# A change to a kernel

A Trainium2 kernel in raw Bass. Each change is traced through the code before it is run; then its result is given, and at the end why.

## The inputs

From the reference program:

~~~python
D_MODEL = 1024
BATCH = 1
SEQ = 512
DEPTH = 2
MLA_HEADS = 4
MLA_Q_LORA = 256
MLA_KV_LORA = 128
MLA_D_NOPE = 128
MLA_D_ROPE = 64
MLA_D_V = 128
ROPE_THETA = 10000.0
DIFF_HEADS = 4
DIFF_D_QK = 64
DIFF_D_V = 2 * DIFF_D_QK
SSD_HEADS = 16
SSD_HEAD_DIM = 64
SSD_D_INNER = SSD_HEADS * SSD_HEAD_DIM
SSD_GROUPS = 4
SSD_STATE = 128
SSD_CONV = 4
SSD_CHUNK = 128
SSD_CONV_DIM = SSD_D_INNER + 2 * SSD_GROUPS * SSD_STATE
D_MIX = MLA_HEADS * MLA_D_V + DIFF_HEADS * DIFF_D_V + SSD_D_INNER
IN_SIZES = (MLA_Q_LORA, MLA_KV_LORA, MLA_D_ROPE,
            DIFF_HEADS * 2 * DIFF_D_QK, DIFF_HEADS * 2 * DIFF_D_QK, DIFF_HEADS * DIFF_D_V,
            SSD_D_INNER, SSD_CONV_DIM, SSD_HEADS)
N_IN = sum(IN_SIZES)
MOE_GROUPS = 4
MOE_EXPERTS_PER_GROUP = 8
N_EXPERTS = MOE_GROUPS * MOE_EXPERTS_PER_GROUP
MOE_TOP_K = 2
D_EXPERT = 512
MOE_BLOCK = 128
Q_BLOCK = 128
NORM_EPS = 1e-6
SUBLN_EPS = 1e-5
kernel_name = 'hybrid_mla_diff_ssd_hmoe'
~~~

The reference program's inputs, by name, type and shape:

~~~text
x: float32 [1, 512, 1024]
c: float32 [1, 1024]
positions: int32 [1, 512]
w_ada: float32 [2, 1024, 6144]
b_ada: float32 [2, 6144]
norm1_w: float32 [2, 1024]
w_in: float32 [2, 1024, 5072]
mla_q_norm_w: float32 [2, 256]
mla_w_uq: float32 [2, 256, 768]
mla_kv_norm_w: float32 [2, 128]
mla_w_ukv: float32 [2, 128, 1024]
diff_lambda: float32 [2, 4, 64]
diff_subln_w: float32 [2, 128]
ssd_conv_w: float32 [2, 4, 2048]
ssd_conv_b: float32 [2, 2048]
ssd_dt_bias: float32 [2, 16]
ssd_a_log: float32 [2, 16]
ssd_d: float32 [2, 16]
ssd_norm_w: float32 [2, 1024]
w_out: float32 [2, 2048, 1024]
norm2_w: float32 [2, 1024]
router_w_group: float32 [2, 1024, 4]
router_b_group: float32 [2, 4]
router_w_expert: float32 [2, 1024, 32]
router_b_expert: float32 [2, 32]
exp_w_gate: float32 [2, 32, 1024, 512]
exp_w_up: float32 [2, 32, 1024, 512]
exp_w_down: float32 [2, 32, 512, 1024]
final_norm_w: float32 [1024]
~~~

## The kernel

This version passes the check below. Parts that the changes do not touch are left out, as marked.

~~~python
import math
from contextlib import ExitStack
import numpy as np
import concourse.bass as bass
from concourse import mybir
F32 = mybir.dt.float32
F32R = mybir.dt.float32r
BF16 = mybir.dt.bfloat16
I32 = mybir.dt.int32
U32 = mybir.dt.uint32
ALU = mybir.AluOpType
ACT = mybir.ActivationFunctionType
AX = mybir.AxisListType.X
P = 128
T, D, L = 512, 1024, 2
TT, KT = T // P, D // P
NH = 4
# ... lines 18 to 21 left out
NG, NE_G = 4, 8
NE = NG * NE_G
# ... lines 24 to 30 left out
SLOPES = [2.0 ** (-8.0 / NH * (h + 1)) for h in range(NH)]
NB_MAX = 42
PAIRS_MAX = 20
NEXT_LAYER = 44
CH = 512
# ... lines 36 to 44 stand in the diff
    i = np.arange(P)
    c[:, C_ID:C_ID + P] = np.eye(P)
    c[:, C_U:C_U + P] = i[:, None] <= i[None, :]
    c[:, C_SU:C_SU + P] = i[:, None] < i[None, :]
    c[:, C_ONE:C_ONE + P] = 1.0
    c[:, C_CM + 384:C_CM + 512] = np.where(i[:, None] >= i[None, :], 0.0, NEG)
    c[:, C_D4:C_D4 + 4] = 4.0 - np.arange(4)
    c[:, C_D32:C_D32 + 32] = 32.0 - np.arange(32)
    c[:, C_E32:C_E32 + 32] = np.arange(32)
    c[:, C_K8:C_K8 + 8] = np.arange(8)
    inv = (1.0 / (np.float32(10000.0) ** (np.arange(0, DR, 2, dtype=np.float32) / np.float32(DR)))).astype(np.float32)
    c[:, C_INV] = np.tile(inv, 4)
# ... lines 57 to 62 stand in the diff
        pay[:, :, s, 0] = tok
# ... lines 64 to 70 stand in the diff
def numbered(names):
    return {n: k for k, n in enumerate(names)}
SSD_FILL = [(n, m) for n in ("DQ", "DK", "DV") for m in range(4)]
UNITS_A = 32
# ... lines 75 to 94 left out
CHUNKS = [("A", j) for j in range(4)] + [("I", j) for j in range(10)] + ["U"] + [("A", j) for j in range(4, 12)] \
    + [("O", j) for j in range(4)]
CHN = numbered(CHUNKS)
NCH = len(CHUNKS)
CHUNK_DMAS = {("I", 9): 3, "U": 7}
IN_COLS = [O_XBC, O_XBC + 512, O_XBC + 1024, O_XBC + 1536, O_Z, O_Z + 512, O_DQ, O_DK, O_DV, O_CQ]
def chunk_slot(n):
    return n + 2 if n < 4 else n % 2
def slot_count(n):
    return sum(16 * CHUNK_DMAS.get(CHUNKS[m], 1) for m in range(2, n + 1) if chunk_slot(m) == chunk_slot(n))
# ... lines 105 to 111 stand in the diff
                  exp_w_gate, exp_w_up, exp_w_down, final_norm_w,
                  k_const, k_pay, k_table, k_lam, k_eid, out, h2_rows, expert_rows, slot_table):
    with ExitStack() as ctx:
        at = {}
        def sb(name, shape, dt=F32):
            at[name] = (nc.sbuf_base + 31) // 32 * 32
            return ctx.enter_context(nc.sbuf_tensor(name, shape, dt))
        def sem(name):
            s = ctx.enter_context(nc.semaphore(name))
            layer_sems.append(s)
            return s
        def kept_sem(name):
            return ctx.enter_context(nc.semaphore(name))
        layer_sems = []
        RING = sb("ring", [P, 2, CHE])
        OV = sb("ov", [P, 4 * CHE])
        X = sb("x_sb", [P, TT, D])
        HT = sb("ht", [P, KT, T])
        MOD = sb("mod", [P, 6, D])
        YA = sb("ya", [P, 2, NH, T])
        F = sb("f_area", [P, 6144])
        TRIG = sb("trig", [P, T])
        CON = sb("con", [P, C_N])
        IDB = sb("ident_bf", [P, P], BF16)
        CMB = sb("causal_bf", [P, P], BF16)
        BC = sb("bc", [P, B_N])
        COLS = sb("cols", [P, R_N])
        MCOL = sb("mod_cols", [P, 2 * KT])
        COND = sb("cond", [P, KT])
        SM = sb("small", [P, 832])
        WDT = sb("w_dt", [P, KT, SH])
        WR = sb("w_router", [P, KT, NG + NE])
        PAY = sb("pay", [P, TT, 2, 4], I32)
        TBL = sb("tbl", [P, NB_MAX, 4], I32)
# ... lines 146 to 151 stand in the diff
            n = int(np.prod(shape))
            v = OV[:, at:at + n]
            return v if len(shape) == 1 else v.rearrange("p (a b) -> p a b", a=shape[0])
        def fa(at, *shape):
            n = int(np.prod(shape))
# ... lines 157 to 163 left out
        DQT, DKT = YA[:, 1], ov(14336, NH, T)
        DVT = YA[:, 0]
        CQT, CKVT, KPE, QN, QP, KN, VT = ov(0, 2, T), ov(1024, T), ov(1536, T), ov(2048, NH, T), ov(4096, NH, T), \
            ov(6144, NH, T), ov(8192, TT, T)
# ... lines 168 to 189 left out
        yaf = YA[:, :, :, :].rearrange("p a h t -> p (a h t)")
        htf = HT[:, :, :].rearrange("p k t -> p (k t)")
        HN_H, HN_L = rounded("hn_high", "ya", 0, KT, T), rounded("hn_low", "mod", 2 * D, KT, T)
        IN_H = [rounded(f"in_high{k}", "ov", 4096 + 2048 * k, 2048) for k in range(2)] + W_H[0:2]
        OUT_H = [rounded(f"out_high{k}", "ov", a, 4, CH) for k, a in enumerate((14336, 12288))]
        Y = [HT[:, 0:4], HT[:, 4:8], YA[:, 1], YA[:, 0]]
        Y_H = [rounded(f"y_high{k}", "f_area", 2048 * k, 4, T) for k in range(2)]
        Y_L = [rounded(f"y_low{k}", a, b, 4, T) for k, (a, b) in enumerate((("ht", 0), ("ht", 2048), ("ya", 2048), ("ya", 0)))]
        XG, YB = [MOD[:, 2], MOD[:, 3]], [htf[:, 3072:4096], MOD[:, 4]]
        GS, HH = htf[:, 2048:2560], htf[:, 2560:3072]
        XG_H, XG_L = ([rounded(f"x_{part}{s}", "ya", 2048 * s + 1024 * k, KT, P) for s in range(2)]
# ... lines 201 to 204 left out
        SEL = CON[:, C_SEL:C_SEL + 1]
        ID, UU, SU, ONE = (CON[:, a:a + P] for a in (C_ID, C_U, C_SU, C_ONE))
        def sm(at, *shape):
            n = int(np.prod(shape))
            v = SM[:, at:at + n]
            if len(shape) == 2:
                v = v.rearrange("p (a b) -> p a b", a=shape[0])
            return v
        SS, MS, RS = sm(0, TT), sm(4, TT), sm(8, TT)
        DTT, ADT, ACS, NACS, EACS, DEND, ETOT, STMP = (sm(16 + 64 * k, TT, SH) for k in range(8))
        ANEG = sm(528, SH)
        MX, NB_, SE, RR = sm(544, 4), sm(548, 4), sm(552, 4), sm(556, 4)
# ... lines 217 to 222 stand in the diff
        CROW = F[0:KT, 4096:4224]
        RM, RV, RP_, RW, R1, R2, R3, R4 = (sm(576 + 4 * k, TT) for k in range(8))
        GL, GE, PEN = sm(608, TT, NG), sm(624, TT, NG), sm(640, TT, NG)
        RROW = sm(656, 2 * TT)
        EL, LM, OH1, OH2, MM, POS, BLK, TMPE, ROWF = (YA[:, 1, k // 4, 128 * (k % 4):128 * (k % 4) + 128]
                                                      .rearrange("p (t e) -> p t e", t=TT) for k in range(9))
        OVE = YA[:, 1, 3, 32:64]
# ... lines 230 to 235 stand in the diff
        s_load = [sem(f"s_load{j}") for j in range(6)]
        s_par = sem("s_par")
        s_par2 = sem("s_par2")
        s_bada = sem("s_bada")
# ... lines 240 to 249 left out
        s_dch = sem("s_dch")
        s_ach = sem("s_ach")
        s_pch = sem("s_pch")
# ... lines 253 to 287 left out
        s_ya = sem("s_ya")
# ... lines 289 to 302 left out
        s_h2 = sem("s_h2")
# ... lines 304 to 307 left out
        s_ge = sem("s_ge")
        s_gf = sem("s_gf")
        s_oh = sem("s_oh")
        s_pp = sem("s_pp")
# ... lines 312 to 317 stand in the diff
        s_xh = sem("s_xh")
        s_xl = sem("s_xl")
        s_unit = sem("s_unit")
        s_hi = sem("s_hi")
# ... lines 322 to 333 left out
        s_ye = sem("s_ye")
        s_slot = [sem("s_slot0"), sem("s_slot1")]
        s_all = sem("s_all")
# ... lines 337 to 342 stand in the diff
        s_con = kept_sem("s_con")
        s_x0 = kept_sem("s_x0")
        s_pro = kept_sem("s_pro")
        s_proa = kept_sem("s_proa")
        s_prod = kept_sem("s_prod")
        s_ada = [kept_sem(f"s_ada{j}") for j in range(2)]
        s_ssx = kept_sem("s_ssx")
        s_msx = kept_sem("s_msx")
        s_rsx = kept_sem("s_rsx")
        s_prov = kept_sem("s_prov")
        s_fout = kept_sem("s_fout")
        s_fw = kept_sem("s_fw")
        s_fst = kept_sem("s_fst")
        s_tick = kept_sem("s_tick")
# ... lines 357 to 388 left out
        def unit_of(buf, v, half=None):
            if half is None:
                return buf[:, :].rearrange("p (k n) -> p k n", k=4)
            if v % UNITS < 8:
# ... lines 393 to 396 left out
        def in_half(buf, u):
            if u >= X_UNITS:
                return buf[:, (u % 2) * 2048:(u % 2 + 1) * 2048].rearrange("p (k n) -> p k n", k=4)
            return buf[:, :].rearrange("p (k n) -> p k n", k=KT)[:, :, (u % 2) * 256:(u % 2) * 256 + 256]
        def in_place(u):
            if u >= X_UNITS:
                return IN_H[2 + u % 2][:, :].rearrange("p (k n) -> p k n", k=4)
            return IN_H[u % 2][:, :].rearrange("p (k n) -> p k n", k=KT)
        def in_slot(u):
            return chunk_slot(CHN[("I", u // 2)])
        def down_bank(v):
            return PS[(5, 6, 7, 5)[v - 8]]
        def more_pairs(eng):
            eng.wait_ge(s_eid, 1)
            return eng.value_load(EID[0:1, 41:42], min_val=15, max_val=PAIRS_MAX - 1)
        @block.sync
        def _(sp):
            sp.dma_start(CON[:, :], k_const).then_inc(s_con, 16)
            sp.dma_start(CROW, c.rearrange("a (k p) -> (a k) p", p=P)).then_inc(s_con, 16)
            sp.dma_start(EID[:, :], k_eid).then_inc(s_con, 16)
# ... lines 417 to 419 left out
            def load_ada(layer, j):
                sp.dma_start(SLOT[2 + j].rearrange("p (k n) -> p k n", k=KT),
# ... lines 422 to 425 left out
            with sp.Fori(0, L) as l:
                def rows(w, o, n):
                    return w[bass.ds(l, 1), :, o:o + n].rearrange("a (k p) n -> p (a k) n", p=P)
                def load_chunk(n):
                    name, dst, landed = CHUNKS[n], SLOT[chunk_slot(n)], s_load[chunk_slot(n)]
                    if n >= 6:
                        sp.wait_ge(*last_group(n - 2))
                    tiles = dst.rearrange("p (k n) -> p k n", k=KT)
                    if name[0] == "A":
                        sp.dma_start(tiles, rows(w_ada, name[1] * CH, CH)).then_inc(landed, 16)
                    elif name == ("I", 9):
                        for a, b, o in ((0, 448, 0), (448, 480, 416), (480, 512, 384)):
                            sp.dma_start(tiles[:, :, a:b], rows(w_in, o, b - a)).then_inc(landed, 16)
                    elif name[0] == "I":
                        sp.dma_start(tiles, rows(w_in, IN_COLS[name[1]], CH)).then_inc(landed, 16)
                    elif name == "U":
                        uq = dst[:, 0:2048].rearrange("p (k h n) -> p k h n", k=2, h=NH)
                        for k in range(2):
                            src = mla_w_uq[bass.ds(l, 1), k * P:(k + 1) * P, :].rearrange("a p (h n) -> (a p) h n", h=NH)
                            for a, b, o in ((0, 192, 0), (192, 224, 160), (224, 256, 128)):
                                sp.dma_start(uq[:, k, :, a:b], src[:, :, o:o + b - a]).then_inc(landed, 16)
                        sp.dma_start(dst[:, 2048:3072],
                                     mla_w_ukv[bass.ds(l, 1)].rearrange("a p n -> (a p) n")).then_inc(landed, 16)
                    else:
                        j = name[1]
                        sp.dma_start(dst.rearrange("p (f n) -> p f n", f=4),
                                     w_out[bass.ds(l, 1), OUT_ROWS[j] * 512:(OUT_ROWS[j] + 1) * 512, :]
                                     .rearrange("a (f p) n -> p (a f) n", p=P)).then_inc(landed, 16)
                small = [(ROWS[R_NW1:R_NW1 + 8, :], norm1_w[bass.ds(l, 1)].rearrange("a (m p) -> (a m) p", p=P)),
                         (ROWS[R_BADA:R_BADA + 16, :], b_ada[bass.ds(l, 1), 0:2 * D].rearrange("a (m p) -> (a m) p", p=P)),
                         (ROWS[R_CW:R_CW + 64, :], ssd_conv_w[bass.ds(l, 1)].rearrange("a k (m p) -> (a k m) p", p=P)),
                         (ROWS[R_CB:R_CB + 16, :], ssd_conv_b[bass.ds(l, 1)].rearrange("a (m p) -> (a m) p", p=P)),
                         (ROWS[R_QN:R_QN + 2, :], mla_q_norm_w[bass.ds(l, 1)].rearrange("a (m p) -> (a m) p", p=P)),
                         (ROWS[R_KN:R_KN + 1, :], mla_kv_norm_w[bass.ds(l, 1)]),
                         (ROWS[R_SUB:R_SUB + 1, :], diff_subln_w[bass.ds(l, 1)]),
                         (BC[:, B_LAM:B_LAM + 256], diff_lambda[bass.ds(l, 1)].rearrange("a k d -> a (k d)").partition_broadcast(P)),
                         (WDT[:, :, :], rows(w_in, O_DT, SH)),
# ... lines 463 to 469 stand in the diff
                load_chunk(3)
                for k, (dst, src) in enumerate(small):
                    if 16 * k == N_PAR:
# ... lines 473 to 475 left out
                def load_bias(a, b):
                    sp.dma_start(MOD[:, a:b, :].rearrange("p a n -> p (a n)"),
                                 b_ada[bass.ds(l, 1), a * D:b * D].partition_broadcast(P)).then_inc(s_bada, 16)
# ... lines 479 to 486 left out
                sp.dma_start(NW2, norm2_w[bass.ds(l, 1)].partition_broadcast(P)).then_inc(s_late, 16)
                sp.dma_start(SNW, ssd_norm_w[bass.ds(l, 1)].partition_broadcast(P)).then_inc(s_late, 16)
                for n in range(8, NCH):
# ... lines 490 to 520 stand in the diff
                following = sp.value_load(EID[0:1, bass.ds(l + NEXT_LAYER, 1)], min_val=0, max_val=L - 1)
                for j in range(2):
                    load_ada(bass.ds(following, 1), j)
                sp.sem_inc(s_end, 1)
# ... lines 525 to 533 left out
            sp.wait_ge(s_fst, 16 * TT)
            for q in s_ada:
                sp.wait_ge(q, 16 * (L + 1))
        @block.gpsimd
# ... lines 538 to 543 stand in the diff
            rstd(RS, MS, TT, s_rsx)
            with pool.Fori(0, L) as l:
# ... lines 546 to 554 stand in the diff
                    pool.memset(XG[s], 0.0).then_inc(s_pch, 1)
                pool.wait_ge(s_pch, 2)
                pool.wait_ge(s_row, 1)
                for t in range(TT):
                    for s in range(2):
                        k = 2 * t + s
                        pool.indirect_dma_start(slot_table, bass.IndirectOffsetOnAxis(ap=ROWI[:, k:k + 1], axis=0), PAY[:, t, s, :], None,
                                                bounds_check=P * NB_MAX - 1, oob_is_err=False).then_inc(s_disp[k], 16)
                pool.wait_ge(s_tbl, 16)
                pool.wait_ge(s_h2st, 16 * TT)
                def gather(s):
                    pool.indirect_dma_start(XG[s], None, h2_rows, bass.IndirectOffsetOnAxis(ap=GIDX[s][:, 0:1], axis=0),
                                            bounds_check=T - 1, oob_is_err=False).then_inc(s_gd[s], 16)
                for s in range(2):
                    pool.tensor_copy(GIDX[s][:, :], TBL[:, s, 0:1].bitcast(U32)).then_inc(s_pch, 1)
                    pool.tensor_copy(SIDX[s][:, 0:3], TBL[:, s, 0:3].bitcast(U32)).then_inc(s_slot[s], 1)
                for s in range(2):
                    pool.wait_ge(s_pch, 3 + s)
                    gather(s)
                more = more_pairs(pool)
                def after(q, value):
                    pool.wait_ge(q, value)
                    pool.sem_inc(s_tick, 1)
                def gather_next(s, col, count):
                    pool.tensor_copy(GIDX[s][:, :], TBL[:, bass.ds(col, 1), 0:1].rearrange("p a b -> p (a b)").bitcast(U32)).then_inc(s_pch, 1)
                    after(s_pch, count + 1)
                    gather(s)
                def scatter(i, s):
                    after(s_ye, i * 4 + (2 * s + 3))
                    pool.indirect_dma_start(expert_rows, bass.IndirectOffsetOnAxis(ap=SIDX[s][:, 1:2], axis=0), YB[s], None,
                                            bounds_check=2 * T - 1, oob_is_err=False).then_inc(s_sd[s], 16)
                for s in range(2):
                    pool.wait_ge(s_xt, s + 1)
# ... lines 588 to 600 stand in the diff
                                         .rearrange("p a b -> p (a b)").bitcast(U32)).then_inc(s_slot[s], 1)
                for s in range(2):
                    after(s_slot[s], more + 1)
                    scatter(more, s)
                for s in range(2):
# ... lines 606 to 612 stand in the diff
                rstd(RS, MS, TT, s_rsx)
                pool.sem_inc(s_end, 1)
                after(s_clr, l + 1)
        @block.scalar
        def _(act):
            act.wait_ge(s_pro, 1)
            act.activation(COND[:, :], PS[2][:, 0:KT], ACT.Silu).then_inc(s_proa, 1)
# ... lines 620 to 626 left out
            with act.Fori(0, L) as l:
                chain = [0]
                def link(ins):
                    chain[0] += 1
                    ins.then_inc(s_ach, 1)
                    act.wait_ge(s_ach, chain[0])
# ... lines 633 to 656 left out
                def in_high(u):
                    if u % 2 == 0:
                        n = CHN[("I", u // 2)]
                        act.wait_ge(s_load[chunk_slot(n)], slot_count(n))
# ... lines 661 to 666 left out
                    act.activation(in_place(u), in_half(SLOT[in_slot(u)], u), ACT.Copy).then_inc(s_inh, 1)
                act.wait_ge(s_mcol, 4)
                in_high(0)
                for k in range(KT):
# ... lines 671 to 691 left out
                act.activation(ANEG, BC[:, B_ALOG:B_ALOG + SH], ACT.Exp)
# ... lines 693 to 779 left out
                def inputs_high(j):
                    if j >= 2:
                        act.wait_ge(s_ou, 2 * j - 2)
                        act.wait_ge(s_ya, 2 * NH)
                    act.activation(Y_H[j % 2][:, :, :], Y[j], ACT.Copy).then_inc(s_yh, 1)
                def out_high(v):
                    n = CHN[("O", v // 2)]
                    if v % 2 == 0:
                        act.wait_ge(s_load[n % 2], slot_count(n))
                    if v >= 2:
                        act.wait_ge(s_ou, v - 1)
                    act.activation(OUT_H[v % 2][:, :, :], out_half(SLOT[n % 2], v), ACT.Copy).then_inc(s_wh, 1)
                for u in range(UNITS_A + 4):
# ... lines 793 to 803 left out
                    if norm_at(u):
                        h = (u - 8) // 4
                        if h >= 1:
                            act.wait_ge(s_ya, h)
# ... lines 808 to 812 left out
                act.wait_ge(s_pv, 2 * NH)
# ... lines 814 to 833 left out
                act.wait_ge(s_ge, 1)
                act.activation(flat(GE), flat(GE), ACT.Exp).then_inc(s_gf, 1)
                act.wait_ge(s_ge, 2)
                act.activation(RW, RW, ACT.Exp).then_inc(s_gf, 1)
# ... lines 838 to 844 stand in the diff
                def rows_high(s, count):
                    act.wait_ge(s_xt, count)
                    act.activation(XG_H[s][:, 0:4, :], tiles4(PS[0]), ACT.Copy)
                    act.activation(XG_H[s][:, 4:8, :], tiles4(PS[1]), ACT.Copy).then_inc(s_xh, 1)
# ... lines 849 to 851 left out
                def gate(i, s):
                    act.wait_ge(s_unit, i * UNITS + (4 * s + 2))
# ... lines 854 to 873 left out
                more = more_pairs(act)
                rows_high(0, 1)
                with act.Fori(0, more) as i:
                    pair(i, True)
                pair(more, False)
# ... lines 879 to 886 left out
        def _(dve):
# ... lines 888 to 893 left out
            dve.tensor_copy(IDB[:, :], ID)
# ... lines 895 to 897 left out
            for t in range(TT):
                dve.tensor_tensor(F[:, 3 * T + t * P:3 * T + (t + 1) * P], posf[:, t * P:(t + 1) * P], ID, ALU.mult)
            olink(dve.tensor_scalar(angle, posf, CON[:, C_INV:C_INV + 1], None, ALU.mult))
            dve.tensor_reduce(POSQ, F[:, 3 * T:4 * T].rearrange("p (t q) -> p t q", t=TT), AX, ALU.add)
            olink(dve.tensor_scalar(turns, angle, 1.0 / (2 * math.pi), CON[:, C_PH:C_PH + 1], ALU.mult, ALU.add))
# ... lines 903 to 905 left out
            c2 = float(np.float32(np.round((2 * math.pi - c1) * 2 ** 22) / 2 ** 22))
            c3 = 2 * math.pi - c1 - c2
            for part in (c1, c2, c3):
                olink(dve.scalar_tensor_tensor(angle, turns, -part, angle, ALU.mult, ALU.add))
            olink(dve.tensor_scalar(turns[:, 0:1], CON[:, C_PH:C_PH + 1], 2 * math.pi, None, ALU.mult))
# ... lines 911 to 915 left out
            with dve.Fori(0, L) as l:
                chain = [0]
                def link(ins):
                    chain[0] += 1
                    ins.then_inc(s_dch, 1)
                    dve.wait_ge(s_dch, chain[0])
                def signal(ins, q, n=1):
                    link(ins)
                    dve.sem_inc(q, n)
# ... lines 925 to 929 left out
                for t in range(TT):
                    if t == 3:
                        dve.wait_ge(s_tr, TRN[("H", 0, 1)] + 1)
                    signal(dve.tensor_scalar(HR[t % 3], X[:, t, :], RS[:, t:t + 1], None, ALU.mult), s_hr)
                def ada_row(j):
                    bank, free, _ = acc_ready(("B", j))
                    row = MOD[:, j // 2, (j % 2) * CH:(j % 2 + 1) * CH]
                    signal(dve.tensor_tensor(row, bank[:, :], row, ALU.add), free)
                def in_low(u):
                    dve.wait_ge(s_inh, u + 1)
                    dve.tensor_tensor(in_half(W_L[in_slot(u)], u), in_half(SLOT[in_slot(u)], u), in_place(u).bitcast(F32),
# ... lines 941 to 945 left out
                link(dve.tensor_tensor(MCOL[:, :], PS[4][:, 0:2 * KT], COLS[:, R_BADA:R_BADA + 2 * KT], ALU.add))
                shift, scale = MCOL[:, 0:KT], MCOL[:, KT:2 * KT]
                link(dve.scalar_tensor_tensor(scale, scale, 1.0, COLS[:, R_NW1:R_NW1 + KT], ALU.add, ALU.mult))
# ... lines 949 to 951 left out
                for k in range(KT):
                    signal(dve.tensor_scalar(HT[:, k, :], HT[:, k, :], scale[:, k:k + 1], shift[:, k:k + 1], ALU.mult, ALU.add), s_hm)
# ... lines 954 to 957 left out
                normed_low(KT - 1)
                in_low(1)
                dve.wait_ge(s_par2, N_PAR2)
                lam = BC[:, B_LAM:B_LAM + 256]
# ... lines 962 to 967 stand in the diff
                        dve.wait_ge(s_sx, m - 1)
                    w = lambda k: COLS[:, R_CW + 16 * k + m:R_CW + 16 * k + m + 1]
                    link(dve.tensor_scalar(CV[m % 2], bank[:, :], w(SC - 1), COLS[:, R_CB + m:R_CB + m + 1], ALU.mult, ALU.add))
# ... lines 971 to 985 left out
                signal(dve.tensor_tensor(DTT, bank[:, 0:TT * SH].rearrange("p (t h) -> p t h", t=TT), per_chunk(BC[:, B_DTB:B_DTB + SH]), ALU.add), free)
# ... lines 987 to 989 left out
                signal(dve.scalar_tensor_tensor(ADT, DTT, -1.0, per_chunk(ANEG), ALU.mult, ALU.mult), s_adt)
                dve.wait_ge(s_dt2, 2)
                link(dve.tensor_tensor(LAM, LT[:, 0:1], LT[:, 1:2], ALU.subtract))
                link(dve.tensor_tensor(LAM, LAM, BC[:, B_LI:B_LI + 1], ALU.add))
                link(dve.tensor_tensor(SUBW, COLS[:, R_SUB:R_SUB + 1], BC[:, B_LI + 1:B_LI + 2], ALU.mult))
# ... lines 995 to 999 left out
                signal(dve.tensor_copy(flat(ETOT), tot), free)
# ... lines 1001 to 1009 left out
                def norm_chunk(cc):
                    dve.wait_ge(s_ssg, 2 * cc + 2)
                    signal(dve.tensor_scalar(MSG[:, cc, :], SSG[:, cc, :], 1.0 / 256, EPS, ALU.mult, ALU.add), s_msg)
# ... lines 1013 to 1016 left out
                    signal(ins, s_ynn)
                for cc in range(TT):
# ... lines 1019 to 1024 left out
                    for g in range(SG):
# ... lines 1026 to 1028 left out
                        signal(dve.tensor_tensor(MT[g % 2], MT[g % 2], cb, ALU.mult), s_mt)
# ... lines 1030 to 1033 left out
                        link(dve.tensor_tensor(heads(YT2, 8), heads(XS[:, cc, cols], 8), each(BC[:, B_D + 8 * hf:B_D + 8 * hf + 8], 8), ALU.mult))
# ... lines 1035 to 1042 left out
                        signal(dve.tensor_tensor(Z[:, cc, cols], YT1, Z[:, cc, cols], ALU.mult), s_yn)
# ... lines 1044 to 1056 left out
                for i in range(TT):
# ... lines 1058 to 1060 left out
                    link(dve.tensor_tensor(DIST[:, i, 0:n], DIST[:, i, 0:n], CON[:, C_CM + 512 - n:C_CM + 512], ALU.subtract))
# ... lines 1062 to 1114 left out
                def out_low(v):
                    slot = CHN[("O", v // 2)] % 2
                    dve.wait_ge(s_wh, v + 1)
                    dve.tensor_tensor(out_half(W_L[slot], v), out_half(SLOT[slot], v), OUT_H[v % 2][:, :, :].bitcast(F32), ALU.subtract).then_inc(s_wl, 1)
                dve.wait_ge(s_bada, 16)
                for u in range(UNITS_A + 4):
# ... lines 1121 to 1140 left out
                    if u == 8:
                        dve.wait_ge(s_crs, 2)
                        evacuated(dve, ("C", 2))
                        signal(dve.scalar_tensor_tensor(CKVT, CKVT, COLS[:, R_KN:R_KN + 1], CS[2], ALU.mult, ALU.mult), s_cn)
                    for name in fills(u - 1):
                        filled(name)
                    if values_at(u) and u >= 22:
                        h = (u - 22) // 4
                        dve.wait_ge(s_pv, NH + h + 1)
                        signal(dve.tensor_copy(YA[:, 0, h, :], PS[7][:, :]), s_ya)
# ... lines 1151 to 1161 left out
                def residual(t):
# ... lines 1163 to 1169 left out
                    signal(dve.tensor_tensor(X[:, t, :], X[:, t, :], H2R[t % 3], ALU.add), s_xr)
                def norm2(t):
                    dve.wait_ge(s_ss2, t + 1)
                    signal(dve.tensor_scalar(MS[:, t:t + 1], SS[:, t:t + 1], 1.0 / D, EPS, ALU.mult, ALU.add), s_ms)
                    dve.wait_ge(s_rs, t + 1)
                    link(dve.scalar_tensor_tensor(H2R[t % 3], X[:, t, :], RS[:, t:t + 1], MOD[:, 4], ALU.mult, ALU.mult))
                    signal(dve.tensor_tensor(H2R[t % 3], H2R[t % 3], MOD[:, 3], ALU.add), s_h2)
# ... lines 1177 to 1181 left out
                for t in range(TT):
                    dve.wait_ge(s_lg, t + 1)
                    dve.tensor_tensor(GL[:, t, :], PS[2 * t][:, 0:NG], BC[:, B_RB:B_RB + NG], ALU.add)
                    link(dve.tensor_tensor(EL[:, t, :], PS[2 * t][:, NG:NG + NE], BC[:, B_RB + NG:B_RB + NG + NE], ALU.add))
# ... lines 1186 to 1195 left out
                first_of_max(PEN, GL, RM, CON[:, C_D4:C_D4 + 4], NG)
                signal(dve.tensor_tensor(GE, GL, per_token(RM, NG), ALU.subtract), s_ge)
                link(dve.tensor_scalar(flat(PEN), flat(PEN), -1.0, -NEG, ALU.add, ALU.mult))
                by_group = lambda v: v.rearrange("p t (g e) -> p (t g) e", g=NG)
                link(dve.tensor_tensor(by_group(LM), by_group(EL),
                                       flat(PEN).rearrange("p (a b) -> p a b", b=1).broadcast_to([P, TT * NG, NE_G]), ALU.add))
                first_of_max(OH1, LM, R1, CON[:, C_D32:C_D32 + 32], NE)
                link(dve.scalar_tensor_tensor(flat(LM), flat(OH1), 2 * NEG, flat(LM), ALU.mult, ALU.add))
                first_of_max(OH2, LM, R2, CON[:, C_D32:C_D32 + 32], NE)
                signal(dve.tensor_tensor(RW, R2, R1, ALU.subtract), s_ge)
                signal(dve.tensor_tensor(MM, OH1, OH2, ALU.add), s_oh)
# ... lines 1207 to 1216 left out
                cnt = PS[1][0:NE, 64:65]
                for k, limit in enumerate((P, 2 * P, 3 * P)):
                    link(dve.tensor_scalar(OVT[:, k:k + 1], cnt, float(limit), None, ALU.is_gt))
                link(dve.tensor_tensor(OVT[:, 0:1], OVT[:, 0:1], OVT[:, 1:2], ALU.add))
                link(dve.tensor_tensor(OVT[:, 0:1], OVT[:, 0:1], OVT[:, 2:3], ALU.add))
                signal(dve.tensor_scalar(OVR, ONE[0:NE, :], OVT[:, 0:1], None, ALU.mult), s_ovt)
                link(dve.tensor_copy(flat(POS), PS[0][:, 0:TT * NE]))
                link(dve.tensor_scalar(flat(BLK), flat(POS), float(P), None, ALU.is_ge))
                for limit in (2 * P, 3 * P):
                    link(dve.scalar_tensor_tensor(flat(BLK), flat(POS), float(limit), flat(BLK), ALU.is_ge, ALU.add))
                link(dve.scalar_tensor_tensor(flat(ROWF), flat(BLK), -float(P), flat(POS), ALU.mult, ALU.add))
                e32 = per_entry(CON[:, C_E32:C_E32 + 32], NE)
                link(dve.tensor_tensor(TMPE, BLK, e32, ALU.subtract))
                dve.wait_ge(s_ov2, 1)
                link(dve.scalar_tensor_tensor(TMPE, TMPE, float(NE - 1), per_entry(PS[2][:, 0:NE], NE), ALU.add, ALU.add))
                link(dve.scalar_tensor_tensor(flat(TMPE), flat(BLK), 0.0, flat(TMPE), ALU.is_gt, ALU.mult))
                link(dve.tensor_tensor(TMPE, TMPE, e32, ALU.add))
                link(dve.scalar_tensor_tensor(flat(ROWF), flat(ROWF), float(NB_MAX), flat(TMPE), ALU.mult, ALU.add))
                chosen = YA[:, 1, 0, 256:512].rearrange("p (s n) -> p s n", s=2)
                picked = YA[:, 1, 2, 256:512]
                link(dve.tensor_tensor(picked.rearrange("p (s n) -> p s n", s=2), chosen,
                                       flat(ROWF).rearrange("p (a n) -> p a n", a=1).broadcast_to([P, 2, TT * NE]), ALU.mult))
                link(dve.tensor_reduce(RROW, picked.rearrange("p (k e) -> p k e", e=NE), AX, ALU.add))
                signal(dve.tensor_copy(ROWI[:, :].rearrange("p (t s) -> p s t", s=2), RROW.rearrange("p (s t) -> p s t", s=2)), s_row)
                link(dve.tensor_copy(OVE, PS[2][:, 64:64 + NE]))
                row0 = lambda v, n: v.rearrange("p (a e) -> p a e", a=1).broadcast_to([1, 8, n])
# ... lines 1243 to 1254 stand in the diff
                    slot, half, kind = unit_matrix(v % UNITS)
                    dve.wait_ge(s_hi, i * UNITS + (v + 1))
                    dve.tensor_tensor(unit_of(W_L[slot], v, half), unit_of(SLOT[slot], v, half),
                                      unit_of(W_H[v % 4], v).bitcast(F32), ALU.subtract).then_inc(s_lo, 1)
# ... lines 1259 to 1262 left out
                def hidden(i, s):
                    dve.wait_ge(s_gs, i * 2 + (s + 1))
                    dve.wait_ge(s_unit, i * UNITS + (4 * s + 4))
                    weight = TBL[:, bass.ds(i * 2 + s, 1), 2:3].rearrange("p a b -> p (a b)").bitcast(F32)
                    dve.scalar_tensor_tensor(HH, PS[3][:, :], weight, GS, ALU.mult, ALU.mult).then_inc(s_hh, 1)
# ... lines 1268 to 1270 left out
                def output_half(i, v):
# ... lines 1272 to 1274 left out
                    dve.wait_ge(s_unit, i * UNITS + (v + 1))
# ... lines 1276 to 1306 left out
                with dve.Fori(0, more) as i:
                    pair(i, True)
                pair(more, False)
                for t in range(TT):
                    dve.wait_ge(s_cmb[t], 16)
                    link(dve.tensor_tensor(CB[t][:, 0:D], CB[t][:, 0:D], CB[t][:, D:2 * D], ALU.add))
                    signal(dve.tensor_tensor(X[:, t, :], X[:, t, :], CB[t][:, 0:D], ALU.add), s_res)
# ... lines 1314 to 1318 left out
            dve.wait_ge(s_rsx, L + 1)
# ... lines 1320 to 1323 left out
        def _(pe):
            pe.wait_ge(s_con, 80)
            pe.transpose(PS[2][:, 0:KT], CROW, ID[0:KT, 0:KT]).then_inc(s_pro, 1)
            pe.wait_ge(s_proa, 2)
            ln = dict(start=True, stop=True)
            with pe.Fori(0, L) as l:
# ... lines 1330 to 1339 left out
                def chunk(name):
                    n = CHN[name]
                    if n < 2:
                        pe.wait_ge(s_ada[n], l * 16 + 16)
                        return SLOT[chunk_slot(n)]
                    pe.wait_ge(s_load[chunk_slot(n)], slot_count(n))
                    return SLOT[chunk_slot(n)]
                def tile_of(v, t):
                    return v[:, t * P:(t + 1) * P]
                def turn(bank, blocks, done):
                    for j, v in enumerate(blocks):
                        ins = pe.transpose(bank[:, j * P:(j + 1) * P], v, ID)
# ... lines 1352 to 1360 left out
                def ada_sum(j):
                    bank = begin(("B", j))
                    pe.wait_ge(s_mrow, j + 1)
                    pe.matmul(bank[:, :], SEL.broadcast_to([P, P]), APS[j % 2], **ln).then_inc(s_acc, 1)
# ... lines 1365 to 1392 left out
                pe.transpose(bank[:, 0:R_N], ROWS, ID[0:R_N, 0:R_N]).then_inc(s_tr, 1)
# ... lines 1394 to 1441 left out
                pe.matmul(bank[:, TT * SH:2 * TT * SH], ONE, flat(ADT), **ln).then_inc(s_acc, 1)
                bank = begin_tr("AT")
                pe.wait_ge(s_acs, 1)
                pe.transpose(bank[0:TT * SH, 0:P], flat(ACS), ID).then_inc(s_tr, 1)
# ... lines 1446 to 1510 left out
                def values(h):
# ... lines 1512 to 1516 left out
                    if h:
                        pe.wait_ge(s_ya, h)
# ... lines 1519 to 1521 left out
                def diff_scores(u):
# ... lines 1523 to 1525 left out
                    for m in range(2):
                        b, rows = 2 * (u % 2) + m, slice(64 * m, 64 * m + 64)
                        ins = pe.matmul(PS[2 + b][:, 0:(i + 1) * P], DQT[rows, h, i * P:(i + 1) * P], DKT[rows, h, 0:(i + 1) * P], **ln)
                    ins.then_inc(s_sc, 1)
                def mla_scores(u):
# ... lines 1531 to 1544 left out
                    pe.matmul(tile_of(out_, i), CMB[:, :], IDB[:, :], start=False, stop=True).then_inc(s_sc, 1)
                def latent(name):
# ... lines 1547 to 1558 left out
                    else:
                        bank = begin(name)
                        pe.matmul(bank[:, :].rearrange("p (h n) -> p h n", h=NH), tile_of(CKVT, h), ukv[:, :, P:2 * P], **ln).then_inc(s_acc, 1)
# ... lines 1562 to 1573 left out
                def fill_attention(name):
# ... lines 1575 to 1583 left out
                    elif kind == "Y":
                        pe.wait_ge(s_ynn, m // 2 + 1)
                        turn(begin(name), [tile_of(Z[:, m // 2, :], 4 * (m % 2) + k) for k in range(4)], s_acc)
# ... lines 1587 to 1595 left out
                for u in range(UNITS_A + 4):
# ... lines 1597 to 1600 left out
                    if norm_at(u):
# ... lines 1602 to 1604 left out
                        pe.matmul(bank[:, :], ONE, SQB, **ln).then_inc(s_acc, 1)
# ... lines 1606 to 1612 left out
                def turn_normed(t):
                    pe.wait_ge(s_h2, t + 1)
                    for q in range(2):
                        for k in range(4):
                            ins = pe.transpose(tile_of(PS[2 * t + q], k), tile_of(H2R[t % 3], 4 * q + k), ID)
# ... lines 1618 to 1622 left out
                pe.wait_ge(s_ya, 2 * NH)
                def out_group(j, t, q):
                    slot = CHN[("O", j)] % 2
                    w_h, w_l = OUT_H[q], out_half(W_L[slot], q)
                    for f in range(4):
                        first, last = j == 0 and f == 0, j == 3 and f == 3
                        y_h, y_l = (tile_of(v[:, f, :], t) for v in (Y_H[j % 2], Y_L[j]))
# ... lines 1630 to 1651 left out
                def logits(t):
                    pe.wait_ge(s_ntf, t + 1)
                    for k in range(KT):
                        ins = pe.matmul(PS[2 * t][:, 0:NG + NE], tile_of(H2T[:, k, :], t), WR[:, k, :], start=(k == 0), stop=(k == KT - 1))
# ... lines 1656 to 1662 left out
                for t in range(TT):
                    for before in range(t):
                        pe.matmul(PS[0][:, t * NE:(t + 1) * NE], ONE, MM[:, before, :], start=(before == 0), stop=False)
                    pe.matmul(PS[0][:, t * NE:(t + 1) * NE], SU, MM[:, t, :], start=(t == 0), stop=True)
                for t in range(TT):
                    ins = pe.matmul(PS[1][0:NE, 64:65], MM[:, t, :], ONE[:, 0:1], start=(t == 0), stop=(t == TT - 1))
                ins.then_inc(s_pp, 1)
                pe.wait_ge(s_ovt, 1)
# ... lines 1671 to 1683 stand in the diff
                    pe.wait_ge(s_lo, i * UNITS + (v + 1))
                    w_h, w_l = unit_of(W_H[v % 4], v), unit_of(W_L[slot], v, half)
                    if kind == "in":
                        bank, t_h, t_l = PS[2 + v // 2 % 2], XG_H[s][:, 4 * half:4 * half + 4, :], XG_L[s][:, 4 * half:4 * half + 4, :]
# ... lines 1688 to 1691 left out
                        pe.matmul(bank[:, :], t_h[:, k, :], w_h[:, k, :], start=(first and k == 0), stop=False)
                        pe.matmul(bank[:, :], t_h[:, k, :], w_l[:, k, :], start=False, stop=False)
                        ins = pe.matmul(bank[:, :], t_l[:, k, :], w_h[:, k, :], start=False, stop=(last and k == 3))
                    ins.then_inc(s_unit, 1)
# ... lines 1696 to 1702 stand in the diff
                    unit(i, 0)
                    unit(i, 1)
                    turn_rows(i, 1)
                    unit(i, 2)
# ... lines 1707 to 1726 left out
                with pe.Fori(0, more) as i:
                    pair(i, True)
                pair(more, False)
# ... lines 1730 to 1732 left out
INS = ["x", "c", "positions", "w_ada", "b_ada", "norm1_w", "w_in", "mla_q_norm_w", "mla_w_uq", "mla_kv_norm_w", "mla_w_ukv",
       "diff_lambda", "diff_subln_w", "ssd_conv_w", "ssd_conv_b", "ssd_dt_bias", "ssd_a_log", "ssd_d", "ssd_norm_w",
       "w_out", "norm2_w", "router_w_group", "router_b_group", "router_w_expert", "router_b_expert",
       "exp_w_gate", "exp_w_up", "exp_w_down", "final_norm_w"]
def kernel(**inputs):
# ... lines 1738 to 1740 left out
    arrays = {f"in_{name}": np.ascontiguousarray(inputs[name]) for name in INS}
# ... lines 1742 to 1750 left out
~~~

## The check

Each version is built for the chip and then run in the instruction-level simulator with its race detector on. The run must end, and the outputs must be finite and agree with the reference within bounds. A version can fail by a data race, a semaphore race, a deadlock, NaN or inf, wrong values, a read of memory that it has not written, or a refusal by the build. The simulator fills memory that was never written with NaN and refuses most reads of bytes that still belong to an earlier tile.

## Change 1, to the kernel above

~~~diff
--- before.py
+++ after.py
@@ -36,9 +36,10 @@
 CHE = KT * CH
 C_ID, C_U, C_SU, C_ONE, C_CM = 0, 128, 256, 384, 512
 C_D4, C_D32, C_E32, C_K8, C_INV, C_PH, C_HALF, C_SEL = 1024, 1028, 1060, 1092, 1100, 1101, 1102, 1103
-C_N = 1104 + 2
+C_PART = 1104
+C_N = 1106
 B_DTB, B_ALOG, B_D, B_RB, B_LAM, B_LI = 0, 16, 32, 48, 84, 340
-B_N = 342
+B_N = 343
 R_CW, R_CB, R_QN, R_KN, R_SUB, R_NW1, R_BADA, R_N = 0, 64, 80, 82, 83, 84, 92, 108
 def shape_constants():
     c = np.zeros((P, C_N), np.float32)
@@ -57,6 +58,7 @@
     c[0:64, C_PH], c[64:96, C_PH], c[96:128, C_PH] = 0.25, 0.5, 0.0
     c[:, C_HALF] = -0.5
     c[::32, C_SEL] = 1.0
+    c[:, C_PART] = i
     pay = np.zeros((P, TT, 2, 4), np.int32)
     tok = np.arange(TT)[None, :] * P + i[:, None]
     for s in range(2):
@@ -64,7 +66,7 @@
         pay[:, :, s, 1] = 2 * tok + s
     table = np.zeros((P, NB_MAX, 4), np.int32)
     table[:, :, 0:2] = 1 << 20
-    lam = np.array([[0.8 - 0.6 * math.exp(-0.3 * l), 1.0 - (0.8 - 0.6 * math.exp(-0.3 * l))] for l in range(L)], np.float32)
+    lam = np.array([[0.8 - 0.6 * math.exp(-0.3 * l), 1.0 - (0.8 - 0.6 * math.exp(-0.3 * l)), l * NE * P] for l in range(L)], np.float32)
     eids = (np.arange(48, dtype=np.int32) % NE)[None, :]
     eids[0, NEXT_LAYER:NEXT_LAYER + L] = [min(l + 1, L - 1) for l in range(L)]
     return {"k_const": c, "k_pay": pay.reshape(P, -1), "k_table": table.reshape(P, -1), "k_lam": lam, "k_eid": eids}
@@ -105,7 +107,6 @@
 UNITS = 12
 def unit_matrix(v):
     return (v // 2 + 2) % 6, v % 2, ("in", "out")[v >= 8]
-SLOT_BASE = [slot_count(max(m for m in range(NCH) if chunk_slot(m) == s)) for s in range(6)]
 def hybrid_kernel(nc, x, c, positions, w_ada, b_ada, norm1_w, w_in, mla_q_norm_w, mla_w_uq, mla_kv_norm_w, mla_w_ukv,
                   diff_lambda, diff_subln_w, ssd_conv_w, ssd_conv_b, ssd_dt_bias, ssd_a_log, ssd_d, ssd_norm_w,
                   w_out, norm2_w, router_w_group, router_b_group, router_w_expert, router_b_expert,
@@ -146,6 +147,8 @@
         EID = sb("eid", [1, 48], I32)
         ROWI = sb("row_idx", [P, 8], U32)
         GIDX = [sb(f"gidx{s}", [P, 1], U32) for s in range(2)]
+        WROW = sb("weight_rows", [P, 40], U32)
+        WIDX = [sb(f"widx{m}", [P, 1], U32) for m in range(6)]
         SIDX = [sb(f"sidx{s}", [P, 4], U32) for s in range(2)]
         SLOT = [RING[:, 0, :], RING[:, 1, :]] + [OV[:, j * CHE:(j + 1) * CHE] for j in range(4)]
         def ov(at, *shape):
@@ -217,6 +220,7 @@
         LAM, LT, SUBW = sm(560, 1), sm(561, 2), sm(563, 1)
         SSG, MSG, RSG = (sm(768 + 16 * k, TT, SG) for k in range(3))
         POSQ = sm(816, TT)
+        PROW = sm(820, 1)
         ACST = F[0:TT * SH, 5376:5504]
         LPR = F[:, 5120:5248]
         ROWS = F[0:R_N, 5504:5632]
@@ -230,6 +234,7 @@
         OVR = YA[0:32, 1, 3, 128:256]
         OVT = YA[0:32, 1, 3, 256:260]
         NPF = YA[0:1, 1, 3, 264:280]
+        EROW = YA[0:1, 1, 3, 280:320]
         KCMP = YA[0:1, 1, 2, 256:512].rearrange("p (k e) -> p k e", k=8)
         BANKS = ctx.enter_context(nc.psum_tensor("banks", [P, 8, 512], F32))
         PS = [BANKS[:, b, :] for b in range(8)]
@@ -312,6 +317,10 @@
         s_ovt = sem("s_ovt")
         s_ov2 = sem("s_ov2")
         s_eid = sem("s_eid")
+        s_erow = sem("s_erow")
+        s_ebc = sem("s_ebc")
+        s_wrow = sem("s_wrow")
+        s_first = sem("s_first")
         s_row = sem("s_row")
         s_tbl = sem("s_tbl")
         s_xt = sem("s_xt")
@@ -337,6 +346,7 @@
         s_cmb = [sem(f"s_cmb{t}") for t in range(TT)]
         s_gd = [kept_sem("s_gd0"), kept_sem("s_gd1")]
         s_sd = [kept_sem("s_sd0"), kept_sem("s_sd1")]
+        s_wd = [kept_sem(f"s_wd{j}") for j in range(6)]
         s_disp = [kept_sem(f"s_disp{k}") for k in range(8)]
         s_end = kept_sem("s_end")
         s_clr = kept_sem("s_clr")
@@ -463,7 +473,7 @@
                          (WR[:, :, 0:NG], rows(router_w_group, 0, NG)),
                          (WR[:, :, NG:], rows(router_w_expert, 0, NE))]
                 for at, n, w in ((B_DTB, SH, ssd_dt_bias), (B_ALOG, SH, ssd_a_log), (B_D, SH, ssd_d),
-                                 (B_RB, NG, router_b_group), (B_RB + NG, NE, router_b_expert), (B_LI, 2, k_lam)):
+                                 (B_RB, NG, router_b_group), (B_RB + NG, NE, router_b_expert), (B_LI, 3, k_lam)):
                     small.append((BC[:, at:at + n], w[bass.ds(l, 1)].partition_broadcast(P)))
                 assert 16 * len(small) == N_PAR + N_PAR2
                 load_chunk(2)
@@ -490,31 +500,14 @@
                     load_chunk(n)
                     if n == CHN[("I", 7)]:
                         load_bias(2, 6)
-                def load_expert(m, e):
-                    slot, kind = (m + 2) % 6, (0, 1, 0, 1, 2, 2)[m]
-                    w = (exp_w_gate, exp_w_up, exp_w_down)[kind][bass.ds(l, 1), bass.ds(e, 1)]
-                    sp.dma_start(SLOT[slot].rearrange("p (k n) -> p k n", k=4 if kind == 2 else KT),
-                                 w.rearrange("a b (k p) n -> p (a b k) n", p=P)).then_inc(s_load[slot], 16)
-                sp.wait_ge(s_ya, 2 * NH)
-                for m in range(3):
-                    load_expert(m, (0, 0, 1)[m])
                 for t in range(TT):
                     sp.wait_ge(s_h2, t + 1)
                     sp.dma_start(h2_rows[t * P:(t + 1) * P, :], H2R[t % 3]).then_inc(s_h2st, 16)
                     sp.wait_ge(s_h2st, 16 * (t + 1))
-                for m in (4, 5, 3):
-                    load_expert(m, (0, 1, 1)[(4, 5, 3).index(m)])
                 for q in s_disp:
                     sp.wait_ge(q, 16)
                 sp.dma_start(TBL[:, :, :].rearrange("p k w -> p (k w)"),
                              slot_table.rearrange("(p k) w -> p (k w)", p=P)).then_inc(s_tbl, 16)
-                more = more_pairs(sp)
-                with sp.Fori(0, more) as i:
-                    e = [sp.value_load(EID[0:1, bass.ds(i * 2 + (2 + s), 1)], min_val=0, max_val=NE - 1) for s in range(2)]
-                    for m in range(6):
-                        s = (0, 0, 1, 1, 0, 1)[m]
-                        sp.wait_ge(s_unit, i * UNITS + (2 * m + 2))
-                        load_expert(m, e[s])
                 sp.wait_ge(s_all, 1)
                 for t in range(TT):
                     sp.dma_start(CB[t], expert_rows[t * 2 * P:(t + 1) * 2 * P, :].rearrange("(p s) d -> p (s d)", s=2)).then_inc(s_cmb[t], 16)
@@ -538,6 +531,7 @@
         def _(pool):
             pool.wait_ge(s_con, 80)
             half = CON[:, C_HALF:C_HALF + 1]
+            gate_rows, up_rows, down_rows = (w.rearrange("l e (p k) n -> (l e p) (k n)", p=P) for w in (exp_w_gate, exp_w_up, exp_w_down))
             def rstd(dst, src, n, done):
                 pool.tensor_tensor(dst, src, half.broadcast_to([P, n]), ALU.pow).then_inc(done, 1)
             pool.wait_ge(s_msx, 1)
@@ -546,9 +540,20 @@
                 for cc in range(TT):
                     pool.wait_ge(s_msg, cc + 1)
                     rstd(RSG[:, cc, :], MSG[:, cc, :], SG, s_rsg)
+                def load_expert(m, rows):
+                    slot, w = (m + 2) % 6, (gate_rows, up_rows, gate_rows, up_rows, down_rows, down_rows)[m]
+                    pool.indirect_dma_start(SLOT[slot], None, w, bass.IndirectOffsetOnAxis(ap=rows, axis=0),
+                                            bounds_check=L * NE * P - 1, oob_is_err=False).then_inc(s_wd[slot], 16)
+                pool.wait_ge(s_first, 1)
+                pool.wait_ge(s_ya, 2 * NH)
+                for m in range(3):
+                    load_expert(m, WROW[:, m // 2:m // 2 + 1])
                 for t in range(TT):
                     pool.wait_ge(s_ms, t + 1)
                     rstd(RS[:, t:t + 1], MS[:, t:t + 1], 1, s_rs)
+                pool.wait_ge(s_h2, TT)
+                for m in (4, 5, 3):
+                    load_expert(m, WROW[:, (0, 0, 1, 1, 0, 1)[m]:(0, 0, 1, 1, 0, 1)[m] + 1])
                 pool.wait_ge(s_tblini, 32)
                 pool.wait_ge(s_oh, 1)
                 for s in range(2):
@@ -588,13 +593,27 @@
                     pool.tensor_copy(GIDX[s][:, :], TBL[:, 2 + s, 0:1].bitcast(U32)).then_inc(s_pch, 1)
                     pool.wait_ge(s_pch, 5 + s)
                     gather(s)
+                def load_next(i, m):
+                    s = (0, 0, 1, 1, 0, 1)[m]
+                    after(s_unit, i * UNITS + (2 * m + 2))
+                    pool.tensor_copy(WIDX[m][:, :], WROW[:, bass.ds(i * 2 + (2 + s), 1)]).then_inc(s_pch, 1)
+                    return s
+                def landed_index(i, k, m):
+                    after(s_pch, i * 8 + k)
+                    load_expert(m, WIDX[m][:, :])
+                pool.wait_ge(s_wrow, 1)
                 with pool.Fori(0, more) as i:
+                    for m in range(5):
+                        load_next(i, m)
+                        landed_index(i, 7 + m, m)
                     after(s_xt, i * 2 + 3)
-                    gather_next(0, i * 2 + 4, i * 2 + 6)
+                    gather_next(0, i * 2 + 4, i * 8 + 11)
                     scatter(i, 0)
                     scatter(i, 1)
+                    load_next(i, 5)
+                    landed_index(i, 13, 5)
                     after(s_xt, i * 2 + 4)
-                    gather_next(1, i * 2 + 5, i * 2 + 7)
+                    gather_next(1, i * 2 + 5, i * 8 + 13)
                     for s in range(2):
                         after(s_sd[s], i * 16 + 16)
                         pool.tensor_copy(SIDX[s][:, 0:3], TBL[:, bass.ds(i * 2 + (2 + s), 1), 0:3]
@@ -606,7 +625,7 @@
                     after(s_sd[s], more * 16 + 16)
                     after(s_gd[s], more * 16 + 32)
                 pool.sem_inc(s_all, 1)
-                for q in (*s_gd, *s_sd, *s_disp):
+                for q in (*s_gd, *s_sd, *s_disp, *s_wd):
                     pool.dma_reset(range(q.num, q.num + 1))
                     pool.sem_clear(q)
                 after(s_msx, l + 2)
@@ -838,7 +857,7 @@
                 def high(i, v):
                     slot, half, kind = unit_matrix(v % UNITS)
                     if half == 0:
-                        act.wait_ge(s_load[slot], i * 16 + (SLOT_BASE[slot] + 16 * (1 + v // UNITS)))
+                        act.wait_ge(s_wd[slot], i * 16 + 16 * (1 + v // UNITS))
                     if v >= 4:
                         act.wait_ge(s_unit, i * UNITS + (v - 3))
                     act.activation(unit_of(W_H[v % 4], v), unit_of(SLOT[slot], v, half), ACT.Copy).then_inc(s_hi, 1)
@@ -962,6 +981,8 @@
                 for k in range(2):
                     link(dve.tensor_tensor(LPR[:, 64 * k:64 * k + 64], lam[:, 128 * k:128 * k + 64], lam[:, 128 * k + 64:128 * k + 128], ALU.mult))
                 signal(dve.tensor_reduce(LT, LPR.rearrange("p (k d) -> p k d", k=2), AX, ALU.add), s_lam)
+                link(dve.tensor_scalar(PROW, CON[:, C_PART:C_PART + 1], BC[:, B_LI + 2:B_LI + 3], None, ALU.add))
+                signal(dve.tensor_scalar(WROW[:, 0:32], CON[:, C_E32:C_E32 + 32], float(P), PROW, ALU.mult, ALU.add), s_first)
                 for m in range(16):
                     bank, free, _ = acc_ready(("X", m))
                     if m >= 2:
@@ -1243,12 +1264,14 @@
                 link(dve.tensor_tensor(KCMP, row0(OVE[0:1, :], NE),
                                        CON[0:1, C_K8:C_K8 + 8].rearrange("p (k a) -> p k a", a=1).broadcast_to([1, 8, NE]), ALU.is_le))
                 link(dve.tensor_reduce(NPF[:, 0:8], KCMP, AX, ALU.add))
-                link(dve.tensor_scalar(EID[0:1, 32:40], NPF[:, 0:8], float(NE - 1), None, ALU.min))
+                signal(dve.tensor_scalar(EROW[:, 0:8], NPF[:, 0:8], float(NE - 1), None, ALU.min), s_erow)
                 over = PS[2][0:1, 128:129]
                 link(dve.tensor_scalar(NPF[:, 8:9], over, 0.0, 15.0, ALU.is_gt, ALU.add))
                 for limit in (2.0, 4.0, 6.0):
                     link(dve.scalar_tensor_tensor(NPF[:, 8:9], over, limit, NPF[:, 8:9], ALU.is_gt, ALU.add))
                 signal(dve.tensor_copy(EID[0:1, 41:42], NPF[:, 8:9]), s_eid)
+                dve.wait_ge(s_ebc, 1)
+                dve.tensor_scalar(WROW[:, 32:40], PS[2][:, 192:200], float(P), PROW, ALU.mult, ALU.add).then_inc(s_wrow, 1)
                 more = more_pairs(dve)
                 dve.sem_inc(s_ye, 1)
                 def low(i, v):
@@ -1671,13 +1694,17 @@
                 pe.matmul(PS[2][:, 0:NE], OVR, SU[0:NE, 0:NE], **ln)
                 pe.matmul(PS[2][:, 64:64 + NE], OVR, UU[0:NE, 0:NE], **ln)
                 pe.matmul(PS[2][:, 128:129], OVR, ONE[0:NE, 0:1], **ln).then_inc(s_ov2, 1)
+                pe.wait_ge(s_erow, 1)
+                pe.matmul(PS[2][:, 192:200], ONE[0:1, :], EROW[:, 0:8], **ln).then_inc(s_ebc, 1)
                 more = more_pairs(pe)
                 def turn_rows(i, s):
                     pe.wait_ge(s_gd[s], i * 16 + 16)
                     for q in range(2):
                         for k in range(4):
-                            ins = pe.transpose(tile_of(PS[q], k), tile_of(XG[s], 4 * q + k), ID)
+                            ins = pe.transpose(tile_of(PS[q], k), every_nth(XG[s], KT, 4 * q + k), ID)
                     ins.then_inc(s_xt, 1)
+                def every_nth(v, n, k):
+                    return v.rearrange("p (d k) -> p k d", k=n)[:, k, :]
                 def unit(i, v):
                     slot, half, kind = unit_matrix(v)
                     s = v // 4 % 2 if kind == "in" else (v - 8) // 2
@@ -1696,7 +1723,7 @@
                 def turn_hidden(i, s):
                     pe.wait_ge(s_hh, i * 2 + (s + 1))
                     for k in range(4):
-                        ins = pe.transpose(tile_of(PS[4], k), tile_of(HH, k), ID)
+                        ins = pe.transpose(tile_of(PS[4], k), every_nth(HH, 4, k), ID)
                     ins.then_inc(s_htp, 1)
                 def pair(i, ahead):
                     pe.wait_ge(s_xl, i * 2 + 1)
~~~

### Trace

1. The diff, in order.
 - Constants: `C_PART` = 1104 stays inside the same `C_N` = 1106; `B_N` grows to 343; `k_lam` gets a third column `l * NE * P`. `SLOT_BASE` goes.
 - Storage: new `WROW` [128,40] U32, six `WIDX` [128,1] U32, `PROW` = sm(820,1), `EROW` = YA[0:1,1,3,280:320].
 - Semaphores: new `s_erow`, `s_ebc`, `s_wrow`, `s_first`, and six kept `s_wd`.
 - SP: all expert loads go. The `B_LI` load becomes 3 wide.
 - Pool: `load_expert` becomes an indirect gather. Loads run before and between the `rstd` calls and in the loop, and the `gather_next` counts change. `s_wd` is reset and cleared.
 - Act: `high` waits on `s_wd`.
 - DVE: writes `PROW`, `WROW[:, 0:32]`, `EROW` and `WROW[:, 32:40]`.
 - PE: one new matmul into `PS[2][:, 192:200]`. The transposes of `XG` and `HH` read strided columns.

2. Constants. `B_LI` 340 plus 3 is 343, so the load fits `BC`. Column 1104 is filled with `i`. The third lam value is 0 or 4096. `PROW` = p + 4096l is linked before it is read as a scalar. `WROW[:, 0:32]` = 128e + p + 4096l is at most 8191, exact in fp32. SM offsets: `POSQ` ends at 820, so `PROW` is free, and 821 < 832. `EROW` starts at 280 where `NPF` ends at 280, and `OVT` ends at 260. No overlap.

3. Space, near the limit. Bytes per partition:
 - RING 32768, OV 65536, X 16384, HT 16384, MOD 24576, YA 16384 and F 24576 give 196608.
 - TRIG 2048, CON 4448 and the two bf16 tensors 512 give 203616.
 - BC 1376, COLS 448, MCOL 64, COND 32 and SM 3328 give 208864.
 - WDT 512, WR 1152, PAY 128, TBL 672, EID 192, ROWI 32, GIDX 64 and SIDX 64 give 211680.
 - WROW 160 and WIDX 192 give 212032.
 The Trainium skill's SBUF page leaves about 208 KiB. There are about 800 bytes left, provided the omitted lines allocate nothing more.

4. Does the new weight layout match the transposes? `gate_rows` takes "(p k) n" with p=128 over 1024 rows: k=8, n=512, a row of 4096. Partition p, tile k holds row 8p+k. `every_nth(XG[s], KT, k)` picks columns 8d+k, so partition d after the transpose holds the same index. For `down_rows`, 512 rows give k=4, n=1024, and `every_nth(HH, 4, k)` gives 4d+k. Both contractions agree. `every_nth` is defined before either helper is called. The row bound is 2·32·128−1 = 8191.

5. Pool counts. Before the loop `s_pch` gets 2 memsets, 2 copies and 2 copies: 6.
 - Trip i=0: `load_next` m=0..4 makes 7..11, each waited as `i*8 + 7 + m`. `gather_next(0, 4, 11)` waits 12. `load_next(0,5)` makes 13 and is waited as 13. `gather_next(1, 5, 13)` waits 14.
 - Trip 1 starts at 14 and waits 15 first. Trip 18, the last possible, starts at 150 and waits 151.
 The largest `WROW` column is 2·18+3 = 39, inside 40. `WIDX[m]` is rewritten on the next trip only after `s_unit` shows that the matrix fetched through it was used.

6. Can the new loop order deadlock? In trip 0, Pool waits `s_unit` 2, 4, 6, 8, 10 before `scatter(0,0)`. Unit 9 being finished (count 10) needs weights already loaded and, as printed, no scatter of the same trip. The next trip's m=0 was requested at count 2, so Act's look-ahead is served. `s_xt` 3 needs the gather of columns 2 and 3, issued before the loop. No cycle appears in the printed lines; parts of `pair` are left out.

7. `s_wd` values: the first loads give each slot 16, and trip i adds 16. Act waits `i*16 + 16*(1 + v // UNITS)`: v=0, i=0 wants 16; v=12, i=0 wants 32. They match. The clear follows the last scatters, which follow `s_ye`, the units and Act's waits. No wait is left pending at the clear.

8. Timing of the early loads. Slots 2..4 are loaded after `s_ya` 8, but SP formerly reached that point only behind its `load_chunk` waits. Slots 5, 0 and 1 were loaded after `s_h2st` reached 64; now only `s_h2` 4 is waited. `s_h2` 4 follows the residuals, so the output weights and `OUT_H` have been consumed. Whether `H2R` lies in one of those slots is in a left-out line, so this stays open and carries no weight in the verdict.

9. The new matmul. PE has:
 `pe.wait_ge(s_erow, 1)`
 `pe.matmul(PS[2][:, 192:200], ONE[0:1, :], EROW[:, 0:8], **ln).then_inc(s_ebc, 1)`
 Operands: K=1, output 8 columns, fp32 integers up to 31. Columns 192:200 miss 64:96 and 128. `start=True` clears bits, not data, so `over` in column 128 keeps its value. The operands and values are fine; what of the bank?

10. DVE order around it: `signal(... EROW ..., s_erow)` completes, then `dve.sem_inc` raises `s_erow`. The next DVE instruction is `tensor_scalar(NPF[:, 8:9], over, ...)` with `over = PS[2][0:1, 128:129]`. Three more `scalar_tensor_tensor` calls read `over` for limits 2, 4, 6. Only afterwards come `s_eid` and `dve.wait_ge(s_ebc, 1)`. PE is released by `s_erow` = 1, before the first of these four reads, and waits for nothing else. So PE writes bank 2 on partitions 0-127 while DVE reads bank 2 on partition 0, in quadrant 0. Nothing orders either before the other.

11. Does disjointness excuse it? The Trainium skill's PSUM page says that a TensorE write and a VectorE read in one bank and quadrant at once collide even at disjoint columns, raising an error and often returning wrong read data. Before the change the other three PS[2] matmuls ended with `s_ov2`, and PE touched PS[2] again only past `s_eid`, after all `over` reads. The new matmul sits ahead of that guard.

12. Later accesses. DVE reads `PS[2][:, 192:200]` after `s_ebc`. PE's unit 0 writes PS[2] again after `s_lo` 1, raised by a DVE instruction behind that read in DVE's FIFO. That one is ordered. `s_wrow` is attached to the write of `WROW[:, 32:40]` and Pool waits on it before the loop. Closed.

13. Weighing: index arithmetic, layout, counts and space hold. The early slot reuse is undecidable from the printed lines. The definite hole is the unordered PE write against the DVE reads of `over` in bank 2, met in the first layer's routing. The forecast is a PSUM bank conflict reported as a race; the remaining doubt is whether the checker reports disjoint columns.

Verdict before the run: it fails with a data race (chance of passing: 13 in 100).

### Result

The version failed with a data race.

~~~text
PsumBankConflict: PSUM bank conflict (core 0): DVE READ(banks) and the earlier PE WRITE(banks) both use PSUM bank 2, partitions 0-31, and nothing orders them: the earlier instruction is PE instruction #1846 and engine DVE is only synchronized with PE instructions through #1845.
Prior Instruction I-5712 :  PE Matmult wait:S[s_erow]>=1 out=[dt.float32@banks_set+1216:[[4096, 128], [1, 8]]] in=[dt.float32@ya_set+3864:[[4096, 1], [1, 8]], dt.float32@con_set+384:[[1106, 1], [1, 128]]] start_tensor_calc=True stop_tensor_calc=True tile_size=(32, 128) tile_position=(0, 0)  update:S[s_ebc]++1
Current Instruction I-3133 : DVE TensorScalarPtr out=[dt.float32@ya_set+3856:[[4096, 1], [1, 1]]] in=[dt.float32@banks_set+1152:[[4096, 1], [1, 1]], 0, 15] op0=AluOpType.is_gt reverse0=False op1=AluOpType.add reverse1=False apply_transpose=False is_tensor_scalar_addr=False is_scalar_tensor_tensor=False is_tensor_tensor_scan=False negate_second_output=False  update:S[s_dch]++1
~~~

## Trying a fix

Steps 9 to 11 found this fault: PE #1846 writes `banks_set+1216`, which is `PS[2][:, 192:200]`, and the first DVE read of `over` is at `banks_set+1152`, column 128. A repair must raise `s_erow` only after all four `over` reads have completed, since that semaphore alone releases the matmul.

~~~diff
--- before.py
+++ after.py
@@ -1265,9 +1265,10 @@
                                        CON[0:1, C_K8:C_K8 + 8].rearrange("p (k a) -> p k a", a=1).broadcast_to([1, 8, NE]), ALU.is_le))
                 link(dve.tensor_reduce(NPF[:, 0:8], KCMP, AX, ALU.add))
-                signal(dve.tensor_scalar(EROW[:, 0:8], NPF[:, 0:8], float(NE - 1), None, ALU.min), s_erow)
+                link(dve.tensor_scalar(EROW[:, 0:8], NPF[:, 0:8], float(NE - 1), None, ALU.min))
                 over = PS[2][0:1, 128:129]
                 link(dve.tensor_scalar(NPF[:, 8:9], over, 0.0, 15.0, ALU.is_gt, ALU.add))
                 for limit in (2.0, 4.0, 6.0):
                     link(dve.scalar_tensor_tensor(NPF[:, 8:9], over, limit, NPF[:, 8:9], ALU.is_gt, ALU.add))
+                dve.sem_inc(s_erow, 1)
                 signal(dve.tensor_copy(EID[0:1, 41:42], NPF[:, 8:9]), s_eid)
                 dve.wait_ge(s_ebc, 1)
~~~

Each `link` waits for its own instruction, so the new `sem_inc` follows the `EROW` write and all four reads of `over`. PE still needs nothing from DVE beyond it, and DVE waits for `s_ebc` later, so no cycle forms. The `s_dch` count and the space stay the same. The remaining risk is a fault that the first one hid, in the Pool loop, its indirect loads or the second layer; the traced counts and layouts hold, which favours a pass. Chance of passing: 77 in 100.

The patched version passed the check.

The run confirms the order: the patched version passed, though it was not run on a chip. The patch cures the fault and gives up only the overlap of the matmul with the `over` reads.

The cause's "must" is too strong: the matmul could instead follow `more_pairs(pe)`, which waits for `s_eid`. The forecast's "PE still needs nothing from DVE beyond it" holds for the matmul only: PE next waits for `s_eid`, raised by DVE.

## Why change 1 failed

The `over` reads stand in the original kernel too. There the last PS[2] matmul before them raised `s_ov2`, which DVE awaited, and `more_pairs(pe)` held PE at `s_eid`, after the reads.

The deciding rule comes from the PSUM skill page and the message: two engines may not touch one bank and quadrant at once, even in disjoint columns. By that page a chip would be harmed if the two overlap: `PSUM_COLLISION`, status 1004, and possibly a wrong `over`, which could give a wrong pair count (not run).

The trace in hindsight. The forecast was right, and steps 9 to 11 decided it. Those steps hold. Recounted: 212032 bytes allocated with about 800 left, `s_pch` 150 at the start of trip 18, last `WROW` column 39.

Step 8 rested on left-out lines for where `H2R` lies, and its ordering of `s_h2` after the output weights was not fully printed. The patched version keeps those loads and passed, so the simulator found no fault there. Step 6 also left parts of `pair` unseen, and no deadlock appeared. Its claim that `s_xt` 3 needs the gathers of columns 2 and 3 asks too much: the third turn reads `XG[0]` and waits for `s_gd[0]`, so it needs column 2 only; column 3 goes to `XG[1]` and is turned for `s_xt` 4. The order of these turns is inferred from the printed counts, and the slip does not change the step's conclusion. Step 13's doubt about disjoint columns is settled by the message.

To carry over. When a change adds or moves an access to a PSUM bank already in use, check that every other engine's access to the same bank and quadrant is ordered either before it or after it, reads and disjoint columns included.
